# A change to a kernel

A Trainium2 kernel in Tile. Each change is traced through the code before it is run; then its result is given, and at the end why.

## The inputs

From the reference program:

~~~python
D_MODEL = 1024
BATCH = 1
SEQ = 1024
DEPTH = 1
DEC_BATCH = 8
DEC_SEQ = 4
PAST_LEN = 8192
PAGE_SIZE = 128
RET_HEADS = 4
RET_DK = 128
RET_DV = 128
RET_W = RET_HEADS * RET_DV
RET_CHUNK = 64
HG_HEADS = 4
HG_DK = 128
HG_DV = 128
HG_W = HG_HEADS * HG_DV
HG_CHUNK = 32
MIX_W = RET_W + HG_W
IN_W = 2 * RET_HEADS * RET_DK + 2 * RET_W + 2 * HG_HEADS * HG_DK + 2 * HG_W
N_MEM = 256
XA_HEADS = 4
XA_HD = D_MODEL // XA_HEADS
D_FF = -(-8 * D_MODEL // (3 * 256)) * 256
ROPE_BASE = 10000.0
EPS = 1e-6
kernel_name = 'hymba_retention_hgrn2_memxattn_step'
_first_inputs = setup_inputs
_narrow_inputs = setup_inputs
~~~

The reference program's inputs, by name, type and shape:

~~~text
x_prompt: float32 [1, 1024, 1024]
x_sample: float32 [8, 4, 1024]
mem_prompt: float32 [1, 256, 1024]
state_ret: float32 [1, 8, 4, 128, 128]
state_hgrn: float32 [1, 8, 4, 128, 128]
cache_mem_k: float32 [1, 8, 256, 4, 256]
cache_mem_v: float32 [1, 8, 256, 4, 256]
g_mix: float32 [1, 1024]
w_in: float32 [1, 1024, 4096]
ret_gain: float32 [1, 512]
hg_gain: float32 [1, 512]
hg_lb: float32 [2, 512]
w_out: float32 [1, 1024, 1024]
g_xa: float32 [1, 1024]
g_mem: float32 [1, 1024]
w_xq: float32 [1, 1024, 1024]
w_xk: float32 [1, 1024, 1024]
w_xv: float32 [1, 1024, 1024]
w_xo: float32 [1, 1024, 1024]
g_ffn: float32 [1, 1024]
w_gate: float32 [1, 1024, 2816]
w_up: float32 [1, 1024, 2816]
w_down: float32 [1, 2816, 1024]
g_final: float32 [1024]
~~~

## The kernel

This version passes the check below. Parts that the changes do not touch are left out, as marked.

~~~python
from contextlib import ExitStack
import numpy as np
import concourse.bass as bass
import concourse.tile as tile
from concourse import mybir
F32 = mybir.dt.float32
F32R = mybir.dt.float32r
U8 = mybir.dt.uint8
I32 = mybir.dt.int32
AF = mybir.ActivationFunctionType
ALU = mybir.AluOpType
AX = mybir.AxisListType
PSUM = bass.MemoryType.PSUM
DRAM = bass.MemoryType.DRAM
P = 128
D = 1024
KT = D // P
TP = 1024
TS = 32
T = TP + TS
GS = (slice(0, 384), slice(384, 768), slice(768, T))
GW = 384
HB = T // 4
BC = ((slice(0, HB), slice(HB, 2 * HB)), (slice(2 * HB, 3 * HB), slice(3 * HB, T)))
EB = ((0, 1, 6, 2, 3, 7, 4, 5), (6, 7, 0, 1, 2, 3, 4, 5))
PRODUCTS = (1, 2, 6, 4, 7, 5, 3)
NH = 4
NB = 8
NC = TP // P
DFF = 2816
FT = DFF // P
# ... lines 32 to 44 stand in the diff
class Item:
    def __init__(self, src, kt, xs, evac, cols=GS, start=None, end=None, l_eng="pool", k0=0):
        self.src, self.kt, self.xs, self.evac, self.cols = src, kt, xs, evac, cols
        self.start, self.end, self.l_eng, self.k0 = start, end, l_eng, k0
        self.ks = range(kt)
        self.pieces = 2
        self.wide = False
        self.steps = None
        self.side_by_side = 3
        self.dst = None
        self.before_last = None
    def prepare(self, n):
        while self.nstep < min(n, len(self.steps)):
            self.steps[self.nstep]()
            self.nstep += 1
    def stepwise(self, ks, steps, before=None):
        self.ks, self.steps, self.nstep = ks, steps, 0
        if before:
            before.before_last = self
def hymba_step(tc, a, outs):
    ctx = ExitStack()
    with ctx:
        ctx.enter_context(tc.manual_schedule())
        build(tc, ctx, a, outs)
def build(tc, ctx, a, outs):
    nc = tc.nc
    y_p, y_s, ret_p, hg_p, mk_o, mv_o, ret_s, hg_s = outs
    pe, act, dve, pool, sp = nc.tensor, nc.scalar, nc.vector, nc.gpsimd, nc.sync
    def newpool(name, bufs=1, stack=ctx, **kw):
# ... lines 74 to 78 left out
    tp = newpool("tp", bufs=2)
    gz = newpool("gz", bufs=2)
    bp = newpool("bp")
    dr = newpool("dr", space=DRAM)
# ... lines 83 to 87 left out
    def sm():
        return psum("sm", 3)
# ... lines 90 to 93 left out
    def tmp(nm):
        return gz.tile([P, GW], F32, name=nm, tag=nm)
    def act_tile(k):
        return ap_.tile([P, T], F32, name=f"a{k}", tag=f"a{k}")
    def btile(i, shape=None, dt=F32):
        return bp.tile(shape or [P, T], dt, name=f"b{i}", tag=f"b{i}")
    def xtile(which, k):
        return xp.tile([P, T], F32R, name=f"x{which}{k}", tag=f"x{which}{k}")
# ... lines 102 to 106 left out
    def drain(*gens):
        todo = list(gens) or list(sides)
        while any(s in sides for s in todo):
            tick()
    def side(gen):
        sides.append(gen)
        return gen
    wq = []
    wstate = {"raw": 0, "split": 0}
    raws, splits = {}, {}
    KH = KT // 2
    def halves(n):
        return [slice(lo, min(n, lo + KH)) for lo in range(0, n, KH)]
# ... lines 120 to 123 left out
    def w_load(src):
        t = wtile("wraw", src.shape[0] // P, F32)
        sp.dma_start(t, src.rearrange("(k p) m -> p k m", p=P))
        return t
    def w_raw():
        i = wstate["raw"]
        if i < len(wq):
# ... lines 131 to 133 left out
            for part in src:
                raws[i].append(w_load(part))
            wstate["raw"] += 1
    def split2(h_, l_, src, e):
        act.activation(h_, src, AF.Copy)
        e.tensor_tensor(l_, src, h_.bitcast(F32), op=ALU.subtract)
    def w_split():
        i = wstate["split"]
        if i < len(wq):
            it = wq[i]
            w = it.dst() if it.dst else None
            splits[i] = ([], [])
            for n_, (ks, raw) in enumerate(zip(halves(it.kt), raws.pop(i))):
                h_, l_ = [t[:, ks] for t in w] if w else [wtile(n, ks.stop - ks.start) for n in ("wh", "wl")]
                split2(h_, l_, raw, (pool, dve)[n_ % 2] if it.l_eng == "both" else pool if it.l_eng == "pool" else dve)
                splits[i][0].append(h_)
                splits[i][1].append(l_)
            wstate["split"] += 1
    def mms(out, pairs, first=True, last=True):
        n = 3 * len(pairs)
        i = 0
        for (lh, ll), (rh, rl) in pairs:
            for l_, r_ in ((lh, rh), (lh, rl), (ll, rh)):
                pe.matmul(out, l_, r_, start=(first and i == 0), stop=(last and i == n - 1))
                i += 1
# ... lines 159 to 161 left out
    def group(it, w, g, nxt=False):
        c = it.cols[g]
        pt = (ob if it.wide and g % 2 else mm)()[:, :c.stop - c.start]
        step = -(-it.kt // it.pieces)
        for lo in range(0, it.kt, step):
            end = lo + step >= it.kt
            mms(pt, pairs_of(it, w, c, it.ks[lo:lo + step]), first=(lo == 0), last=end)
# ... lines 169 to 176 left out
    def k_outer(it, w):
        banks = [f()[:, :c.stop - c.start] for f, c in zip((mm, ob, ob), it.cols[:it.side_by_side])]
        for n_, k in enumerate(it.ks):
            it.prepare(n_ + LEAD + 1)
            for pt, c in zip(banks, it.cols):
                mms(pt, pairs_of(it, w, c, (k,)), first=(n_ == 0), last=(n_ == it.kt - 1))
# ... lines 183 to 185 left out
        for g, pt in enumerate(banks):
# ... lines 187 to 190 left out
    def run(items):
        for it in items:
# ... lines 193 to 196 left out
            w = splits.pop(i)
# ... lines 198 to 209 left out
    ident = cst.tile([P, P], F32, name="ident")
# ... lines 211 to 215 left out
    qmask = [cst.tile([P, NB * 36], F32, name=f"qmask{i}") for i in range(2)]
# ... lines 217 to 223 left out
    rb = {"t": tp.tile([P, T], F32, name="rbc", tag="rbc", bufs=1)}
    def split_cols(dst, src, c, scale=None):
        xh, xl = dst
        if scale is None:
            act.activation(xh[:, c], src[:, c], AF.Copy)
            for e, cc in ((dve, slice(c.start, c.start + DVE_L)), (pool, slice(c.start + DVE_L, c.stop))):
                e.tensor_tensor(xl[:, cc], src[:, cc], xh[:, cc].bitcast(F32), op=ALU.subtract)
        else:
            act.activation(xh[:, c], src[:, c], AF.Copy, scale=scale)
            dve.scalar_tensor_tensor(xl[:, c], src[:, c], scale, xh[:, c].bitcast(F32), op0=ALU.mult, op1=ALU.subtract)
    def rstd_small(out, ss, n, scale=1.0 / D, eps=EPS):
        rows = out.shape[0]
        t = tp.tile([P, 16], F32, name="rs", tag="rs", bufs=3)
        dve.tensor_scalar(t[:rows, :n], ss, scale, eps, op0=ALU.mult, op1=ALU.add)
        pool.tensor_tensor(out, t[:rows, :n], nhalf[:rows, :n], op=ALU.pow)
    def bcast_cols(out, r, rows):
        pe.matmul(out, r.to_broadcast([rows, P]), ident[:rows, :rows], start=True, stop=True)
    def add_square(acc, x, c, first):
        if first:
            act.activation(acc[:, c], x[:, c], AF.Square)
        else:
            sq = tmp("sg")
            w = c.stop - c.start
            act.activation(sq[:, :w], x[:, c], AF.Square)
            pool.tensor_tensor(acc[:, c], acc[:, c], sq[:, :w], op=ALU.add)
    def rstd_bcast(acc, extra):
        st = sm()
        for i in range(9):
            rows = P if i < 8 else TS
            pe.matmul(st[:rows, i:i + 1], acc[:, i * P:i * P + rows], ones[:, 0:1], start=True, stop=True)
        r = tp.tile([P, 16], F32, name="rr", tag="rr", bufs=2)
        rstd_small(r[:, 0:8], st[:, 0:8], 8)
        rstd_small(r[:TS, 8:9], st[:TS, 8:9], 1)
        yield
        yield
        yield
        t = tp.tile([P, T], F32, name="rbc", tag="rbc", bufs=1)
        rb["t"] = t
        for j in range(3):
            lo, hi = j * 512, min(T, j * 512 + 512)
            pt = sm()
            for i in range(lo // P, -(-hi // P)):
                rows = min(P, T - i * P)
                bcast_cols(pt[:, i * P - lo:i * P - lo + rows], r[:rows, i:i + 1], rows)
            if extra == 1.0:
                dve.tensor_copy(t[:, lo:hi], pt[:, :hi - lo])
            else:
                dve.tensor_scalar(t[:, lo:hi], pt[:, :hi - lo], extra, None, op0=ALU.mult)
# ... lines 272 to 278 stand in the diff
    ret_ms = hw.tile([TS, NH, TS], F32, name="ret_ms")
    cols = hw.tile([P, 4, NH], F32, name="cols")
    lmask = hw.tile([P, len(HLEVELS), P], I32, name="lmask", tag="lmask")
    bsel = hw.tile([TS, NB], F32, name="bsel")
    def hwt(tag, shape=None, bufs=1, dt=F32):
        return hw.tile(shape or [P, T], dt, name=tag, tag=tag, bufs=bufs)
    def Qt(j):
        return hwt("Q") if j % 2 else btile(2)
    def Kt(j):
        return hwt("K") if j % 2 else btile(3)
    rope = []
    X = {"h": [xtile("h", k) for k in range(KT)], "l": [xtile("l", k) for k in range(KT)]}
    heads = {}
    def xs():
        return X["h"], X["l"]
    def w_in(col):
        return a["w_in"][0, :, col * P:(col + 1) * P]
    def own_rows(t):
        return t.rearrange("p (b x) -> p b x", x=36)[:, :, 0:4]
    def to_tokens(src, dst, parts, scale=None, sscale=None):
        kw = {} if scale is None else {"scale": scale}
        for half in parts:
            if half < 2:
                pt = sm()
                for c in range(4):
                    lo = half * 512 + c * P
                    pe.transpose(pt[:, c * P:(c + 1) * P], src[:, lo:lo + P], ident)
                act.activation(dst[:, half * 512:half * 512 + 512], pt, AF.Copy, **kw)
            else:
                pt = sm()
                pe.transpose(pt[:TS, :P], src[:, TP:T], ident)
                act.activation(dst[:TS, TP:TP + P], pt[:TS, :P], AF.Copy, **({} if sscale is None else {"scale": sscale}))
    def mix(j, q, att, atts, vtok, ktok, dec, decs, s0, s_out_p, s_out_s, eps):
        gate = heads[j]
        s0t = hwt("s0", [P, NB, P])
        sp.dma_start(s0t, s0.rearrange("b c e -> c b e"))
# ... lines 315 to 326 left out
        def outputs(half):
            po = ob()
            for c in range(4):
                cc = half * 4 + c
                dst = po[:, c * P:(c + 1) * P]
                pe.matmul(dst, att[:, cc * P:(cc + 1) * P], vtok[:, cc * P:(cc + 1) * P], start=True, stop=(cc == 0))
                if cc:
                    pe.matmul(dst, q[:, cc * P:(cc + 1) * P], S[:, cc - 1], start=False, stop=True)
            return po.rearrange("p (c e) -> p c e", c=4)
        def norm1(po, n, rows):
            on = hwt("on", [P, 4, P], bufs=2)
            act.activation(on[:rows, :n], po, AF.Square)
            s_ = tp.tile([P, 4], F32, name="oss", tag="oss", bufs=3)
            dve.tensor_reduce(s_[:rows, :n], on[:rows, :n], axis=AX.X, op=ALU.add)
            r = tp.tile([P, 4], F32, name="orr", tag="orr", bufs=3)
            rstd_small(r[:rows, :n], s_[:rows, :n], n, 1.0 / P, eps(rows))
            return on, r
        def norm2(po, n, rows, on, r):
            dve.tensor_tensor(on[:rows, :n], po, r[:rows, :n].unsqueeze(2).to_broadcast([rows, n, P]), op=ALU.mult)
        def back(on, n, rows, lo):
            pt = sm()
            for c in range(n):
                pe.transpose(pt[:, c * P:c * P + rows], on[:rows, c], ident[:rows, :rows])
# ... lines 350 to 352 left out
        pool.tensor_copy(own_rows(qm), q[:, TP:T].rearrange("p (b t) -> p b t", t=4))
# ... lines 354 to 365 left out
        sp.dma_start(s_out_p, S[:, NC - 1])
# ... lines 367 to 369 left out
        pe.matmul(pso[:TS, :P], atts, vtok[:TS, TP:TP + P], start=True, stop=False)
        for b in range(NB):
            pe.matmul(pso[:TS, :P], qm[:, b * 32:b * 32 + 32], s0t[:, b], start=False, stop=(b == NB - 1))
# ... lines 373 to 375 left out
        for half in range(2):
            vx = hwt("vx", [TS, 4, P])
            dve.tensor_tensor(vx, vtok[:TS, TP:TP + P].unsqueeze(1).to_broadcast([TS, 4, P]),
                              bsel[:, half * 4:half * 4 + 4].unsqueeze(2).to_broadcast([TS, 4, P]), op=ALU.mult)
# ... lines 380 to 383 left out
            pe.matmul(u, ktok[:TS, TP:TP + P], vx.rearrange("p b e -> p (b e)"), start=True, stop=True)
            if half == 0:
                back(ns[0], 1, TS, TP)
# ... lines 387 to 390 left out
        sp.dma_start(s_out_s.rearrange("b c e -> c b e"), s0t)
    def hgrn_chain(h, t):
# ... lines 393 to 401 left out
        for half in range(2):
            pt = sm()
            for c in range(4):
                cs = slice((half * 4 + c) * P, (half * 4 + c + 1) * P)
                pe.matmul(pt[:, c * P:(c + 1) * P], kk[:, cs], q[:, cs], start=True, stop=True)
            dve.tensor_tensor(att[:, half * 512:half * 512 + 512].rearrange("p (c t) -> p c t", c=4),
                              pt.rearrange("p (c t) -> p c t", c=4),
                              ident.unsqueeze(1).to_broadcast([P, 4, P]), op=ALU.mult)
        pt = sm()
        pe.matmul(pt[:TS, :TS], kk[:, TP:T], q[:, TP:T], start=True, stop=True)
        dve.tensor_tensor(q, q, f1, op=ALU.mult)
        dve.tensor_tensor(atts, pt[:TS, :TS], ident[:TS, :TS], op=ALU.mult)
# ... lines 414 to 416 left out
        while n <= 64:
            W = T if n <= 2 else TP
# ... lines 419 to 422 left out
            pt = sm()
# ... lines 424 to 434 left out
            if n <= 2:
                pts = sm()
                b0 = TP // (2 * n)
                pe.matmul(pts[:TS, :16], kk[:, TP:T], q2[:, b0:nb, 1, :], start=True, stop=True)
            fv = fn[:, off:off + W // n].rearrange("p (b two) -> p b two", two=2)
            pool.tensor_tensor(k2[:, :, 0, :], k2[:, :, 0, :], fv[:, :, 1:2].to_broadcast([P, nb, n]), op=ALU.mult)
            dve.tensor_tensor(q2[:, :, 1, :], q2[:, :, 1, :], fv[:, :, 0:1].to_broadcast([P, nb, n]), op=ALU.mult)
            noff = 0 if n == 1 else off + (T if n <= 4 else TP) // n
# ... lines 443 to 447 left out
            elif n == 32:
                a4 = att.rearrange("p (c i two n) -> p c i two n", i=2, two=2, n=32)
                p4 = pt.rearrange("p (c i n) -> p c i n", i=2, n=32)
                act.activation(a4[0:32, :, 0, 1, :], p4[0:32, :, 0, :], AF.Copy)
                act.activation(a4[64:96, :, 1, 1, :], p4[0:32, :, 1, :], AF.Copy)
            else:
                act.activation(att.rearrange("p (c two n) -> p c two n", two=2, n=64)[0:64, :, 1, :],
                               pt[0:64].rearrange("p (c n) -> p c n", n=64), AF.Copy)
# ... lines 456 to 459 left out
            if n == 2:
                f4s = f2[:, noff + TP // 4:noff + T // 4]
# ... lines 462 to 468 left out
        yield from mix(4 + h, q, att, atts, vtok, ktok, lambda c: fdec[:, c:c + 1], lambda b: f4s[:, b:b + 1],
                       a["state_hgrn"][0, :, h], hg_p[0, 0, h], hg_s[0, :, h], lambda rows: EPS)
    def ret_chain(h, t):
# ... lines 472 to 485 left out
        for half in range(2):
            pt = sm()
            for c in range(4):
                cs = slice((half * 4 + c) * P, (half * 4 + c + 1) * P)
                pe.matmul(pt[:, c * P:(c + 1) * P], kk[:, cs], q[:, cs], start=True, stop=True)
            dve.tensor_tensor(att[:, half * 512:half * 512 + 512].rearrange("p (c t) -> p c t", c=4),
                              pt.rearrange("p (c t) -> p c t", c=4),
                              ret_m[:, h].unsqueeze(1).to_broadcast([P, 4, P]), op=ALU.mult)
            yield
        pt = sm()
        pe.matmul(pt[:TS, :TS], kk[:, TP:T], q[:, TP:T], start=True, stop=True)
        dve.tensor_tensor(atts, pt[:TS, :TS], ret_ms[:, h], op=ALU.mult)
        yield from mix(h, q, att, atts, vtok, ktok, lambda c: g_h ** P, lambda b: g_h ** 4,
# ... lines 499 to 502 left out
    def gate_item(j):
# ... lines 504 to 506 left out
        def ev(pt, g):
            w, c = width(g), GS[g]
            z, s = tmp("z"), tmp("sg")
# ... lines 510 to 519 left out
    def hgrn_items(h):
# ... lines 521 to 523 left out
        def ev_q(pt, g):
            w, c = width(g), GS[g]
            z, s = tmp("z"), tmp("sg")
# ... lines 527 to 531 left out
        def ev_f(pt, g):
            w, c = width(g), GS[g]
            z, s = tmp("z"), tmp("sg")
# ... lines 535 to 543 left out
        order[-1].end = lambda: (drain_heads(), side(hgrn_chain(h, t)))
        return order
    def ret_items(h):
        t = {}
        def rot_item(col, nm, alloc):
            def start():
                t[nm] = alloc()
            def ev(pt, g):
                w, c = width(g), GS[g]
                s, z = tmp("sg"), tmp("z")
                act.activation(s[0:64, :w], pt[64:128], AF.Copy)
                act.activation(s[64:128, :w], pt[0:64], AF.Copy)
                dve.tensor_tensor(z[:, :w], pt, rope[0][:, c], op=ALU.mult)
                pool.tensor_tensor(s[:, :w], s[:, :w], rope[1][:, c], op=ALU.mult)
                pool.tensor_tensor(t[nm][:, c], z[:, :w], s[:, :w], op=ALU.add)
            return Item(w_in(col), KT, xs, ev, start=start)
        def last_chain():
            for n_, _ in enumerate(ret_chain(h, t)):
                for _ in range(1 + PAUSES.get(n_, 1)):
                    yield
        iv = v_item(8 + h, t, lambda: (drain_heads(), side(ret_chain(h, t) if h < NH - 1 else last_chain())))
        iq, ik = rot_item(h, "q", lambda: Qt(h)), rot_item(4 + h, "k", lambda: Kt(h))
        return [gate_item(h), iq, ik, iv] if h < NH - 1 else [iq, ik, iv, gate_item(h)]
    def drain_heads():
        drain()
    mix_items = [it for h in range(NH) for it in hgrn_items(h)] + [it for h in range(NH) for it in ret_items(h)]
# ... lines 570 to 575 left out
    def load_x(i):
        if i < 8:
            sp.dma_start(xt[i], a["x_prompt"][0, i * P:(i + 1) * P])
        else:
            sp.dma_start(xt[8][:TS], a["x_sample"].rearrange("b t d -> (b t) d"))
# ... lines 581 to 586 left out
    def put_gains(i):
# ... lines 588 to 590 left out
        pe.transpose(g_ps[:, 0:n], gts[i], ident[:n, :n])
        dve.tensor_copy(gains[:, lo:lo + n], g_ps[:, 0:n])
    GO = (2, 0, 1)
    act.dma_start(ident, a["c_ident"])
# ... lines 595 to 607 left out
    act.activation(lw[:, 0, 0:1], ones[:, 0:1], AF.Exp)
# ... lines 609 to 613 left out
    ss = tp.tile([P, 16], F32, name="ss", tag="ss", bufs=1)
    rx = tp.tile([P, 16], F32, name="rr", tag="rr", bufs=2)
    junk = [hwt("S", [P, D]), hwt("s0", [P, D])]
    def x_unit(g, k):
        c = GS[g]
        w = width(g)
        pt = (sm if k % 2 else ob)()[:, :w]
        for i, rows in tiles_of(g):
            lo = i * P - c.start
            pe.transpose(pt[:, lo:lo + rows], xt[i][:rows, k * P:(k + 1) * P], ident[:rows, :rows])
        act.activation(X["h"][k][:, c], pt, AF.Copy, scale=gain("g_mix", k))
        if k % 2:
            act.activation(xraw[k][:, c], pt, AF.Copy)
        else:
            dve.tensor_copy(xraw[k][:, c], pt)
        dve.scalar_tensor_tensor(X["l"][k][:, c], pt, gain("g_mix", k), X["h"][k][:, c].bitcast(F32), op0=ALU.mult, op1=ALU.subtract)
    def x_squares(i, rows):
        if i % 2:
            act.activation(junk[0][:rows], xt[i][:rows], AF.Square, accum_out=ss[:rows, i:i + 1])
        else:
            dve.scalar_tensor_tensor(junk[1][:rows], xt[i][:rows], 1.0, xt[i][:rows], op0=ALU.mult, op1=ALU.mult, accum_out=ss[:rows, i:i + 1])
# ... lines 635 to 637 left out
        pt = ub()
# ... lines 639 to 641 left out
    def lower_bound():
# ... lines 643 to 645 left out
        dve.tensor_tensor(lw[:, 1], lb0, lw[:, 0], op=ALU.subtract)
        dve.tensor_tensor(lw[:, 2], lb1, lw[:, 0], op=ALU.subtract)
        act.activation(lw[:, 1:3], lw[:, 1:3], AF.Exp)
        act.activation(lw[:, 0, 0:1], ones[:, 0:1], AF.Sigmoid)
        dve.tensor_tensor(lw[:, 3], lw[:, 1], lw[:, 2], op=ALU.add)
        dve.reciprocal(lw[:, 3], lw[:, 3])
# ... lines 652 to 662 left out
    first = mix_items[:2]
    w_first = []
    for it in first:
        it.start()
    banks = None
    def first_mms(j, g, k):
        mms(banks[j], pairs_of(first[j], w_first[j], GS[g], (k,)), first=(k == 0), last=(k == KT - 1))
    for n_, (g, k) in enumerate(xunits):
        if n_ + AHEAD < len(xunits):
            x_unit(*xunits[n_ + AHEAD])
        if k == 0:
            banks = [mm()[:, :width(g)] for _ in first]
        if n_ == 0:
            w_first.append(splits.pop(0))
        first_mms(0, g, k)
        if n_ < W1:
            if n_ == W1 - 1:
                w_split()
                w_first.append(splits.pop(1))
# ... lines 682 to 694 left out
        if k == KT - 1:
            first[0].evac(banks[0], g)
# ... lines 697 to 700 left out
            first[1].evac(banks[1], g)
        if n_ == KT:
            w_raw()
            w_raw()
            for t, n in ((lmask, "c_lmask"), (bsel, "c_bsel")):
                sp.dma_start(t, a[n])
    w_raw()
    done[0] = 2
    for k in (4, 5, 6, 7, 0, 1, 2, 3):
        sp.dma_start(xT_d[k], xraw[k])
    rope += [btile(0), btile(1)]
    for t, n in ((ret_m, "c_ret_m"), (ret_ms, "c_ret_ms"), (cols, "c_cols"), (rope[0], "c_cos"), (rope[1], "c_sin")):
        sp.dma_start(t, a[n])
# ... lines 714 to 720 left out
    def mem_load():
        mT = [btile(4, [P, 4, NMEM]), btile(5, [P, 4, NMEM])]
        kvs["mT"] = mT
        mss = tp.tile([P, 4], F32, name="mss", bufs=1)
        for c in range(2):
            for i in range(2):
                mtok = hwt("lmask", [P, 512])
                sp.dma_start(mtok, a["mem_prompt"][0, i * P:(i + 1) * P, c * 512:(c + 1) * 512])
                yield
                yield
                pt = sm()
                for k in range(4):
                    pe.transpose(pt[:, k * P:(k + 1) * P], mtok[:, k * P:(k + 1) * P], ident)
                dve.tensor_copy(mT[c][:, :, i * P:(i + 1) * P], pt.rearrange("p (k t) -> p k t", k=4))
                act.activation(mtok, mtok, AF.Square, accum_out=mss[:, 2 * c + i:2 * c + i + 1])
                yield
        dve.tensor_tensor(mss[:, 0:2], mss[:, 0:2], mss[:, 2:4], op=ALU.add)
        mr = tp.tile([P, 2], F32, name="mr", bufs=1)
        rstd_small(mr, mss[:, 0:2], 2)
        kvs["mr"] = mr
    def mem_split():
        hh, ll = [[xtile(w_, k) for w_ in "hl"] for k in (3, 2)]
        kvs["memh"], kvs["meml"] = ([x[:, :4 * NMEM].rearrange("p (k t) -> p k t", k=4) for x in xx] for xx in (hh, ll))
        pt = sm()
        for i in range(2):
            bcast_cols(pt[:, i * P:(i + 1) * P], kvs["mr"][:, i:i + 1], P)
        kvs["rbm"] = tp.tile([P, T], F32, name="rbc", tag="rbc", bufs=1)
        dve.tensor_copy(kvs["rbm"][:, :NMEM], pt[:, :NMEM])
        kvs["k32"] = [btile(i, [P, 4, NMEM]) for i in range(2)]
        kvs["vh"] = [btile(2, [P, D], F32R), btile(3, [P, D], F32R)]
    def mem_split_k(k):
        src = kvs["mT"][k // 4][:, k % 4]
        h_, l_ = kvs["memh"][k // 4][:, k % 4], kvs["meml"][k // 4][:, k % 4]
        act.activation(h_, src, AF.Copy, scale=gain("g_mem", k))
        dve.scalar_tensor_tensor(l_, src, gain("g_mem", k), h_.bitcast(F32), op0=ALU.mult, op1=ALU.subtract)
    def k32(m):
        return kvs["k32"][m // 4][:, m % 4]
    def kv_proj_item(wname, m, is_k, l_eng):
        def ev(pt, g):
            if is_k:
                t32 = k32(m)
            else:
                t32 = tmp("sg")[:, :NMEM]
            dve.tensor_tensor(t32, pt, kvs["rbm"][:, :NMEM], op=ALU.mult)
            def rest():
                yield
                tt = sm()[:, :NMEM]
                for i in range(2):
                    pe.transpose(tt[:, i * P:(i + 1) * P], t32[:, i * P:(i + 1) * P], ident)
                st = tmp("z")[:, :NMEM]
                act.activation(st, tt, AF.Copy)
                ms = slice(m * P, (m + 1) * P)
                if not is_k:
                    for i in range(2):
                        act.activation(kvs["vh"][i][:, ms], tt[:, i * P:(i + 1) * P], AF.Copy)
                        dve.tensor_tensor(kvs["vl"][i][:, ms], tt[:, i * P:(i + 1) * P], kvs["vh"][i][:, ms].bitcast(F32), op=ALU.subtract)
                out = mk_o if is_k else mv_o
                yield
                sp.dma_start(out[0, 0].rearrange("(i p) h d -> p i (h d)", p=P)[:, :, ms], st.rearrange("p (i e) -> p i e", i=2))
            side(rest())
        def start():
            if m == 0 and is_k:
                mem_split()
            if m == 0 and not is_k:
                kvs["vl"] = [btile(4, [P, D], F32R), btile(5, [P, D], F32R)]
        def mem_xs():
            return ([kvs[w_][k // 4][:, k % 4] for k in range(KT)] for w_ in ("memh", "meml"))
        it = Item(a[wname][0, :, m * P:(m + 1) * P], KT, mem_xs, ev, cols=(slice(0, NMEM),), l_eng=l_eng, start=start)
# ... lines 789 to 793 left out
    def residual_item(wname, st, m, ks, last, order=ORD, cols=GS):
        def ev(pt, g):
            c = cols[g]
            x = st["x"][m]
            dve.tensor_tensor(x[:, c], pt, x[:, c], op=ALU.add)
            if last:
                add_square(st["acc"], x, c, m == order[0])
        def end():
            if last and "after" in st:
                st["after"](m)
        rows = slice(ks.start * P, ks.stop * P)
# ... lines 805 to 812 left out
    q32 = {}
    def xq_item(m):
        def start():
            q32[m] = act_tile(m)
        def ev(pt, g):
            dve.tensor_tensor(q32[m][:, GS[g]], pt, rb["t"][:, GS[g]], op=ALU.mult)
# ... lines 819 to 826 left out
    for h in range(1, NH):
        if h == NH - 1:
            side(rope_scale())
        run(mix_items[4 * h:4 * h + 4])
    for h in range(NH):
        if h == 1:
            side(mem_load())
        run(mix_items[16 + 4 * h:16 + 4 * h + 4])
    def new_operands():
        X.update({w_: [None] * KT for w_ in "hl"})
    def split_k(k, src):
        X["h"][k], X["l"][k] = xtile("h", k), xtile("l", k)
        split_cols((X["h"][k], X["l"][k]), src, slice(0, T))
    def reload(m, src_d, st):
        st["x"][m] = act_tile(m)
        sp.dma_start(st["x"][m], src_d[m])
    def split_o(k):
        split_k(k, heads[k])
    def split_heads():
        for i in range(6):
            yield
        for k in ORD[:6]:
            split_o(k)
            yield
            yield
            yield
            reload(k, xT_d, st_c)
            yield
    new_operands()
    side(split_heads())
    run(k_items)
    run(v_items)
    drain()
# ... lines 860 to 871 stand in the diff
    st_c["after"] = after_c
    nothing = lambda: None
    c_items[0].stepwise(ORD, [nothing] * 6 + [lambda k=k: split_o(k) for k in ORD[6:]] + [lambda k=k: reload(k, xT_d, st_c) for k in ORD[6:]])
    c_items[-1].ks = ORD
    new_x = {w_: [None] * KT for w_ in "hl"}
    def split_next(k, src, scale):
        new_x["h"][k], new_x["l"][k] = xtile("h", k), xtile("l", k)
# ... lines 879 to 928 stand in the diff
        e = kv.tile([P, n, NMEM], F32, name="e", tag=tag, bufs=bufs)
        s_ = tp.tile([P, 2], F32, name="sme", bufs=3)
        for i in range(n):
            act.activation(e[:rows, i], pt[:, i], AF.Exp, bias=nm[:rows, i:i + 1], accum_out=s_[:rows, i:i + 1])
        return e, s_
    def div_rows(e, s_, n, rows=P):
        r = tp.tile([P, 2], F32, name="smr", bufs=3)
        dve.reciprocal(r[:rows, :n], s_[:rows, :n])
        for i in range(n):
            act.activation(e[:rows, i], e[:rows, i], AF.Copy, scale=r[:rows, i:i + 1])
    def attend(h):
        es, phl = {}, {}
        def stage_a(it):
            pt = sm()
            for tt in range(2):
                ts = slice(it * 256 + tt * P, it * 256 + (tt + 1) * P)
                for e_ in range(2):
                    pe.matmul(pt[:, tt * NMEM:(tt + 1) * NMEM], q32[2 * h + e_][:, ts], k32(2 * h + e_), start=(e_ == 0), stop=(e_ == 1))
            es[it] = exp_rows(pt.rearrange("p (t m) -> p t m", t=2), 2)
        def stage_n(it):
            div_rows(*es[it], 2)
        def stage_b(it):
            e = es.pop(it)[0]
            pt = ob()
            for tt in range(2):
                for i in range(2):
                    pe.transpose(pt[:, i * 256 + tt * P:i * 256 + (tt + 1) * P], e[:, tt, i * P:(i + 1) * P], ident)
            ph = kv.tile([P, 2, 256], F32R, name="ph", tag="ph", bufs=2)
            pl = kv.tile([P, 2, 256], F32R, name="pl", tag="pl", bufs=2)
            p3 = pt.rearrange("p (i t) -> p i t", i=2)
            act.activation(ph, p3, AF.Copy)
            dve.tensor_tensor(pl, p3, ph.bitcast(F32), op=ALU.subtract)
            phl[it] = (ph, pl)
        def stage_c(it):
            ph, pl = phl.pop(it)
            po = ub()
            for e_ in range(2):
                es_ = slice((2 * h + e_) * P, (2 * h + e_ + 1) * P)
                mms(po[:, e_ * 256:(e_ + 1) * 256], [((kvs["vh"][i][:, es_], kvs["vl"][i][:, es_]), (ph[:, i], pl[:, i])) for i in range(2)])
            for e_ in range(2):
                act.activation(q32[2 * h + e_][:, it * 256:(it + 1) * 256], po[:, e_ * 256:(e_ + 1) * 256], AF.Copy)
        for ops in ("a0", "n0a1", "b0", "n1a2", "c0", "b1", "n2a3", "c1", "b2", "n3c2", "b3", "c3"):
            for n_ in range(0, len(ops), 2):
# ... lines 972 to 1055 stand in the diff
            tick()
    def rstd_later(st, extra):
        yield
# ... lines 1059 to 1064 stand in the diff
        new_o["h"][k], new_o["l"][k] = xtile("h", k), xtile("l", k)
        split_cols((new_o["h"][k], new_o["l"][k]), q32[k], slice(0, T))
    ea_items[0].stepwise(range(4), [lambda k=k: split_attended(k) for k in range(4)] + [lambda m=m: reload(m, x1_d, st_e) for m in range(3)], xq_items[-1])
    ea_items[0].side_by_side = 2
    for h in range(NH):
        run(xq_items[2 * h:2 * h + 2])
        ready[0] = min(h + 1, NH - 1)
# ... lines 1072 to 1078 stand in the diff
    reload(3, x1_d, st_e)
    ready[0] = NH
    def split_later():
        for k in range(4, KT):
            while min(finished.values()) <= k // 2:
                yield
            split_attended(k)
            yield
            reload(k, x1_d, st_e)
    side(split_later())
    run(ea_items[1:])
    drain()
    kv_ctx.close()
    ff = newpool("ff", reuse_waits="tile")
    x2 = st_e["x"]
    acc = tp.tile([P, T], F32, name="rbc", tag="rbc", bufs=1)
    st_e["acc"] = acc
    p_d = dr.tile([FT, P, T], F32, name="p_d")
    def slot(nm, dt=F32R):
        if nm[0] == "n":
            return ff.tile([P, T], dt, name=nm, tag=nm)
        return btile(int(nm[1]), None, dt) if nm[0] == "b" else xp.tile([P, T], dt, name=f"x{nm}", tag=f"x{nm}")
    XSLOT = ((("n0", "n1"), ("n2", "n3"), ("n4", "n5"), ("b0", "b1"), ("b2", "b3"), ("b4", "b5"), ("h0", "l0")),
             tuple((f"h{i}", f"l{i}") for i in range(1, 8)))
    XB, held = [None, None], [False]
# ... lines 1104 to 1106 left out
    def x_rstd(b):
        n, w = 6, HB // 3
        bc = slice(2 * HB * b, 2 * HB * (b + 1))
        st = sm()
        for i in range(n):
            pe.matmul(st[:w, i:i + 1], acc[:, bc.start + i * w:bc.start + (i + 1) * w], ones[:, 0:1], start=True, stop=True)
        r = tp.tile([P, 16], F32, name="rr", tag="rr", bufs=2)
        rstd_small(r[:w, :n], st[:w, :n], n)
        yield
        yield
        for h in range(2):
            pt = sm()
# ... lines 1119 to 1121 left out
            if h:
                act.activation(acc[:, c], pt[:, :HB], AF.Copy)
# ... lines 1124 to 1126 left out
    def normed(dst, k, c, fast):
        if fast:
            dve.scalar_tensor_tensor(dst, x2[k][:, c], gain("g_ffn", k), acc[:, c], op0=ALU.mult, op1=ALU.mult)
        else:
            act.activation(dst, x2[k][:, c], AF.Copy, scale=gain("g_ffn", k))
            pool.tensor_tensor(dst, dst, acc[:, c], op=ALU.mult)
    def x_first(ready_):
        yield from x_rstd(0)
        while not ready_():
            yield
        XB[0] = [[quarters(slot(nm)) for nm in pair] for pair in XSLOT[0]]
        srcs = {}
        def load(q):
            srcs[q] = ff.tile([P, 4 * HB], F32, name="sil", tag=f"sil{q % 2}")
            for j in range(2):
                normed(srcs[q][:, 2 * HB * j:2 * HB * (j + 1)], q + NQ * j, slice(0, 2 * HB), j == 0)
        load(0)
        yield
        for q in range(NQ):
            while not held[0] and (q >= HOLD or done[0] >= freed + EB_FREE):
                yield
            if q + 1 < NQ:
                load(q + 1)
                yield
            src = quarters(srcs.pop(q))
            b11, b12, b21, b22 = (src[:, i] for i in range(4))
            t = ff.tile([P, 2 * HB], F32, name="pt", tag=f"pt{q % 2}")
            t1, t2, t3, t4 = t[:, :HB], t[:, HB:], b12, b11
            dve.tensor_tensor(t1, b12, b11, op=ALU.subtract)
            dve.tensor_tensor(t2, b22, t1, op=ALU.subtract)
            pool.tensor_tensor(t3, b22, b12, op=ALU.subtract)
            for n_, x in enumerate((b11, b21, t2, t4, t3, t1, b22)):
                if n_ == 3:
                    dve.tensor_tensor(t4, t2, b21, op=ALU.subtract)
# ... lines 1161 to 1163 left out
    def x_second():
        XB[1] = []
        c1, c2 = BC[1]
        pairs = (slice(0, 2), slice(2, NQ))
        def scratch(nm):
            return quarters(slot(nm, F32))
        def out(x, e, nms=None):
            h_, l_ = (quarters(slot(nm)) for nm in (nms or XSLOT[1][len(XB[1])]))
            for qs in pairs:
                split2(h_[:, qs], l_[:, qs], x[:, qs], e)
            XB[1].append((h_, l_))
        def diff(out_, x, y):
            for qs in pairs:
                dve.tensor_tensor(out_[:, qs], x[:, qs], y[:, qs], op=ALU.subtract)
        b11, b21, b12, b22, t1, t2 = (scratch(nm) for nm in ("h5", "l7", "l5", "h6", "l6", "h7"))
# ... lines 1179 to 1190 left out
        diff(t2, b22, t1)
        out(t2, dve)
        yield
        t4 = t2
        diff(t4, t2, b21)
# ... lines 1196 to 1203 left out
        h_, l_ = (quarters(slot(nm)) for nm in ("h6", "l6"))
# ... lines 1205 to 1210 left out
        XB[1].append((h_, l_))
# ... lines 1212 to 1214 left out
    def unit_prep(entries):
# ... lines 1216 to 1218 left out
        for n_ in range(len(entries)):
# ... lines 1220 to 1222 left out
            for n, src in enumerate((a11, a12, s2, a22, s3, s1, s4)):
                wops[i] = [wtile(w_, NQ) for w_ in ("wh", "wl")]
                split2(*wops[i], src, (dve, pool)[n in (1, 5)])
                if n == 0:
                    dve.tensor_tensor(s1, a21, a22, op=ALU.add)
                    dve.tensor_tensor(s2, s1, a11, op=ALU.subtract)
                if n == 2:
                    pool.tensor_tensor(s3, a11, a21, op=ALU.subtract)
                if n == 3:
                    pool.tensor_tensor(s4, a12, s2, op=ALU.subtract)
# ... lines 1233 to 1237 left out
    class Unit:
# ... lines 1239 to 1250 left out
        def result(self, b, i, x, y):
            dst = quarters(sil[b])[:, i]
            if self.is_gate:
                dve.tensor_tensor(dst, x, y, op=ALU.add)
                act.activation(dst, dst, AF.Silu)
            else:
                t = self.v[b][:, HB:]
                dve.tensor_tensor(t, x, y, op=ALU.add)
                if self.direct:
                    side(self.rest(b, i, t, dst))
                else:
                    pool.tensor_tensor(dst, t, dst, op=ALU.mult)
        def rest(self, b, i, t, dst):
            dve.tensor_tensor(dst, t, dst, op=ALU.mult)
            h_, l_ = self.direct[i // 2]()
            split2(h_[:, BC[b][i % 2]], l_[:, BC[b][i % 2]], dst, dve)
            yield
        def post(self, no, b):
            pt = self.banks[b]
            if no == 1:
                self.t[b], self.u[b] = tmp("z")[:, :HB], tmp("sg")[:, :HB]
                self.v[b] = ff.tile([P, 2 * HB], F32, name="pt", tag=f"pt{b}")
                act.activation(self.t[b], pt, AF.Copy)
            elif no == 6:
                dve.tensor_tensor(self.u[b], pt, self.t[b], op=ALU.add)
            elif no == 4:
                dve.tensor_tensor(self.v[b][:, :HB], self.u[b], pt, op=ALU.subtract)
# ... lines 1278 to 1289 left out
        def store(self, b, i):
# ... lines 1291 to 1293 left out
            def out():
                yield
                sp.dma_start(p_d[self.f + i][:, 2 * b * HB:2 * (b + 1) * HB], src)
            side(out())
    def run_units(entries, prep, at=None):
        i = 0
        for n_, u in enumerate(entries):
# ... lines 1301 to 1303 left out
            for n, no in enumerate(PRODUCTS):
                while len(XB[1] or ()) < min(n + 2, len(PRODUCTS)):
                    next(x1, None)
                w = wops.pop(i)
                for b in range(2):
                    mms(u.bank(b), [((w[0][:, q], w[1][:, q]), (XB[b][n][0][:, q], XB[b][n][1][:, q])) for q in range(NQ)])
# ... lines 1310 to 1321 left out
    pX = [{"h": {}, "l": {}} for _ in FPARTS]
# ... lines 1323 to 1328 left out
    def p_raw(n, i):
        t = slot(STAGE[nstage[0] % len(STAGE)], F32)
        nstage[0] += 1
        sp.dma_start(t, p_d[FPARTS[n][i]])
# ... lines 1333 to 1346 left out
    def p_load(n):
        k = len(FPARTS[n])
        raw = [p_raw(n, i) for i in range(len(STAGE))]
        for _ in range(8):
            yield
        for i in range(k):
# ... lines 1353 to 1356 left out
            if len(raw) < k:
                raw.append(p_raw(n, len(raw)))
            yield
    ups[-1].direct = [lambda i=i: p_operand(0, 4 + i) for i in range(2)]
    def down_item(n, m):
        fs = FPARTS[n]
        ms = slice(m * P, (m + 1) * P)
        def ev(pt, g):
            dve.tensor_tensor(x2[m][:, GS[g]], pt, x2[m][:, GS[g]], op=ALU.add)
        def start():
            if m == 0 and n + 1 < len(FPARTS):
                side(p_load(n + 1))
# ... lines 1369 to 1371 left out
    last = downs[-1]
    nf = len(FPARTS[-1])
    def resident(m):
        def dst():
            names = SETS[0][10:12] if m == 2 else SETS[0][2 * (m - 3):2 * (m - 2)]
            return [slot(nm)[:, :nf * P].rearrange("p (k m) -> p k m", k=nf) for nm in names]
        return dst
    for m in range(2, KT):
        last[m].dst = resident(m)
        last[m].l_eng = "dve" if m % 2 else "pool"
# ... lines 1382 to 1384 left out
    x0 = side(x_first(lambda: done[0] >= freed))
    prep = unit_prep(entries)
    def first_weights():
        while wstate["raw"] < len(wq):
            yield
        next(prep)
    side(first_weights())
# ... lines 1392 to 1398 left out
    for _ in rstd:
        pass
    x1 = x_second()
    def at_last():
        side(p_first())
# ... lines 1404 to 1409 left out
    def all_prep():
        yield from prep
# ... lines 1412 to 1419 left out
    def y_tile():
        nm = yslots[yn[0] % len(yslots)]
        yn[0] += 1
        return slot(nm, F32)[:, :D]
    class Out:
# ... lines 1425 to 1442 left out
        def store(self):
# ... lines 1444 to 1450 left out
            dst = y_p[0, t0:t0 + rows] if self.i < 8 else y_s.rearrange("b t d -> (b t) d")
# ... lines 1452 to 1503 left out
def shape_constants():
# ... lines 1505 to 1529 left out
    for i, n in enumerate(HLEVELS):
        t = np.arange(P).reshape(-1, 2, n)[:, 1].reshape(-1)
        blk = t // (2 * n)
# ... lines 1533 to 1552 left out
~~~

## The check

Each version is built for the chip and then run in the instruction-level simulator with its race detector on. The run must end, and the outputs must be finite and agree with the reference within bounds. A version can fail by a data race, a semaphore race, a deadlock, NaN or inf, wrong values, a read of memory that it has not written, or a refusal by the build. The simulator fills memory that was never written with NaN and refuses most reads of bytes that still belong to an earlier tile. Tile gives a tile its slot at its first write; tiles of one tag take their slots in the order in which the code first writes them, while other ready work may be reordered; a deadlock over slots is found when the kernel is built.

## Change 1, to the kernel above

~~~diff
--- before.py
+++ after.py
@@ -32,13 +32,13 @@
 NMEM = 256
 EPS = 1e-6
 XA = 6
+KTB = 12
+KLEAD = 2
 PAUSES = {1: 2, 8: 2, 9: 2, 14: 0, 15: 0, 16: 0, 17: 0}
 LEAD = 3
-QB = 5
 LEADW = 3
 HOLD = 3
 EB_FREE = 5
-LEADS = 6
 DVE_L = 672
 W1 = 4
 HLEVELS = (1, 2, 4, 8, 16)
@@ -272,7 +272,6 @@
             yield
     xT_d = dr.tile([KT, P, T], F32, name="xT_d")
     x1_d = dr.tile([KT, P, T], F32, name="x1_d")
-    qs_d = dr.tile([NH, TS, NMEM], F32, name="qs_d")
     hw_ctx = ExitStack()
     hw = newpool("hw", stack=hw_ctx)
     ret_m = hw.tile([P, NH, P], F32, name="ret_m")
@@ -860,12 +859,6 @@
     hw_ctx.close()
     kv_ctx = ExitStack()
     kv = newpool("kv", stack=kv_ctx, reuse_waits="tile")
-    sct = kv.tile([P, 2, P], F32, name="sct")
-    masked = [kv.tile([P, NB * 36], F32R, name=f"masked{i}") for i in range(4)]
-    zero = tmp("z")[:, :NB * 36]
-    pool.memset(zero, 0.0)
-    for m in masked:
-        act.activation(m, zero, AF.Copy)
     def after_c(m):
         sp.dma_start(x1_d[m], st_c["x"][m])
     st_c["acc"] = tp.tile([P, T], F32, name="rbc", tag="rbc", bufs=1)
@@ -879,50 +872,29 @@
         split_cols((new_x["h"][k], new_x["l"][k]), src, slice(0, T), scale)
     xq_items[0].stepwise(ORD, [lambda k=k: split_next(k, st_c["x"][k], gain("g_xa", k)) for k in ORD], c_items[-1])
     run(c_items)
-    def sample_q(h):
-        pt = sm()
-        for e in range(2):
-            pe.transpose(pt[:TS, e * P:(e + 1) * P], q32[2 * h + e][:, TP:T], ident)
-        qt = tmp("z")[:TS, :NMEM]
-        dve.tensor_copy(qt, pt[:TS, :NMEM])
-        sp.dma_start(qs_d[h], qt)
-    def sample_scores(h):
-        qbs, kbs = {}, {}
+    keyT, kstate = {}, {"made": 0, "used": 0}
+    def sample_keys():
+        kbs = {}
         def load(n):
-            b, t2 = n // 2, n % 2
-            if b < NB:
-                if t2 == 0:
-                    kbs[b] = kv.tile([P, 2, NMEM], F32, name="kb", bufs=3)
-                    sp.dma_start(kbs[b], a["cache_mem_k"][0, b, :, h].rearrange("(i p) d -> p i d", p=P))
-                qbs[n] = kv.tile([P, 2, NMEM], F32, name="qb", bufs=QB)
-                sp.dma_start(qbs[n], qs_d[h, 2 * n:2 * n + 2].unsqueeze(0).to_broadcast([P, 2, NMEM]))
-        yield
-        sample_q(h)
-        yield
-        for n in range(QB - 1):
+            if n < NH * NB:
+                kbs[n] = kv.tile([P, 2, NMEM], F32, name="kb", bufs=KLEAD + 1)
+                sp.dma_start(kbs[n], a["cache_mem_k"][0, n % NB, :, n // NB].rearrange("(i p) d -> p i d", p=P))
+        for n in range(KLEAD):
             load(n)
-        for i in range(LEADS):
-            yield
-        pend = []
-        for n in range(2 * NB):
-            load(n + QB - 1)
-            qb, kb = qbs.pop(n), kbs[n // 2]
-            c0 = h * TS + n * 2
-            for pr, dst in pend:
-                act.activation(pr, pr, AF.Copy, accum_out=dst)
-            pend = []
-            for i in range(2):
-                for t in range(2):
-                    dst = sct[:, i, c0 + t:c0 + t + 1]
-                    if i and t:
-                        pr = tmp("z")[:, :NMEM]
-                        pool.tensor_tensor(pr, kb[:, i], qb[:, t], op=ALU.mult)
-                        pend.append((pr, dst))
-                    else:
-                        dve.scalar_tensor_tensor(tmp("sg")[:, :NMEM], kb[:, i], 1.0, qb[:, t], op0=ALU.mult, op1=ALU.mult, accum_out=dst)
-            yield
-        for pr, dst in pend:
-            act.activation(pr, pr, AF.Copy, accum_out=dst)
+            yield
+        for n in range(NH * NB):
+            while kstate["made"] - kstate["used"] >= KTB:
+                yield
+            load(n + KLEAD)
+            pt = sm()
+            kb = kbs.pop(n)
+            for e_ in range(2):
+                for i in range(2):
+                    pe.transpose(pt[:, (2 * e_ + i) * P:(2 * e_ + i + 1) * P], kb[:, i, e_ * P:(e_ + 1) * P], ident)
+            keyT[n] = kv.tile([P, 2, NMEM], F32, name="keyT", bufs=KTB)
+            act.activation(keyT[n], pt.rearrange("p (e m) -> p e m", e=2), AF.Copy)
+            kstate["made"] += 1
+            yield
     def exp_rows(pt, n, rows=P, tag="e", bufs=2):
         nm = tp.tile([P, 2], F32, name="nm", bufs=3)
         dve.tensor_reduce(nm[:rows, :n], pt, axis=AX.X, op=ALU.max, negate=True)
@@ -972,84 +944,65 @@
                 {"a": stage_a, "n": stage_n, "b": stage_b, "c": stage_c}[ops[n_]](int(ops[n_ + 1]))
             yield
             yield
-    def sample_out(h):
-        vbs = {}
-        tag, bufs = ("qb", QB) if h == NH - 1 else ("vb", 2)
-        def load(b):
-            if b < NB:
-                vbs[b] = kv.tile([P, 2, NMEM], F32, name="vb", tag=tag, bufs=bufs)
-                sp.dma_start(vbs[b], a["cache_mem_v"][0, b, :, h].rearrange("(i p) d -> p i d", p=P))
-        if h < NH - 1:
-            for b in range(bufs):
-                load(b)
-        while finished["k"] <= h:
-            yield
-        for i in range(3):
-            yield
-        pt = sm()[:, :NMEM]
-        for i in range(2):
-            pe.transpose(pt[:TS, i * P:(i + 1) * P], sct[:, i, h * TS:(h + 1) * TS], ident)
-        e, s_ = exp_rows(pt[:TS].rearrange("p (i m) -> p i m", i=1), 1, TS, "vbh", 4)
-        if h == NH - 1:
-            for b in range(bufs):
-                load(b)
-        yield
-        div_rows(e, s_, 1, TS)
-        yield
-        yield
-        pt = sm()[:, :2 * TS]
-        for i in range(2):
-            pe.transpose(pt[:, i * TS:(i + 1) * TS], e[:TS, 0, i * P:(i + 1) * P], ident[:TS, :TS])
-        for i in range(2):
-            p3 = pt[:, i * TS:(i + 1) * TS].rearrange("p (b t) -> p b t", t=4)
-            act.activation(own_rows(masked[i]), p3, AF.Copy)
-            dve.tensor_tensor(own_rows(masked[2 + i]), p3, own_rows(masked[i]).bitcast(F32), op=ALU.subtract)
-        yield
-        so_ = sm()[:TS, :NMEM]
-        rate = 2 if h == NH - 1 else 1
-        lag = rate + 1
-        split = {}
-        for n in range(2 * NB + lag):
-            if n < 2 * NB:
-                b, i = n // 2, n % 2
-                if i == 0:
-                    load(b + bufs)
-                vh = kv.tile([P, NMEM], F32R, name="vbh", tag="vbh", bufs=4)
-                vl = kv.tile([P, NMEM], F32R, name="vbl", bufs=4)
-                act.activation(vh, vbs[b][:, i], AF.Copy)
-                (dve if rate == 2 and i else pool).tensor_tensor(vl, vbs[b][:, i], vh.bitcast(F32), op=ALU.subtract)
-                split[n] = (vh, vl)
-            if n >= lag:
-                u = n - lag
-                bs = slice(u // 2 * TS, u // 2 * TS + TS)
-                mms(so_, [((masked[u % 2][:, bs], masked[2 + u % 2][:, bs]), split.pop(u))], first=(u == 0), last=(u == 2 * NB - 1))
-            if n % rate == rate - 1:
-                yield
-        so32 = tmp("z")[:TS, :NMEM]
-        dve.tensor_copy(so32, so_)
-        yield
-        yield
-        pt = sm()[:, :2 * TS]
+    vbs = {}
+    def load_values(h):
+        for b in range(NB):
+            vbs[h, b] = kv.tile([P, 2, NMEM], F32, name="vb", bufs=NB)
+            sp.dma_start(vbs[h, b], a["cache_mem_v"][0, b, :, h].rearrange("(i p) d -> p i d", p=P))
+    def sample_attend(h):
+        while queried[0] <= h or kstate["made"] < (h + 1) * NB:
+            yield
+        yield
+        st = sm()
+        for blk in range(2):
+            for e_ in range(2):
+                for j in range(4):
+                    pe.matmul(st[32 * j:32 * j + 32, blk * NMEM:(blk + 1) * NMEM], q32[2 * h + e_][:, TP:T],
+                              keyT[h * NB + 4 * blk + j][:, e_], start=(e_ == 0), stop=(e_ == 1))
+        e, s_ = exp_rows(st.rearrange("p (b m) -> p b m", b=2), 2, P, "es", 1)
+        kstate["used"] += NB
+        yield
+        div_rows(e, s_, 2)
+        yield
+        pt = sm()
+        for blk in range(2):
+            for i in range(2):
+                n = 2 * blk + i
+                pe.transpose(pt[:, n * P:(n + 1) * P], e[:, blk, i * P:(i + 1) * P], ident)
+        pT = kv.tile([P, 512], F32, name="pT", bufs=1)
+        dve.tensor_copy(pT, pt)
+        yield
+        so_ = sm()
+        for blk in range(2):
+            for i in range(2):
+                n = 2 * blk + i
+                for j in range(4):
+                    pe.matmul(so_[32 * j:32 * j + 32, blk * NMEM:(blk + 1) * NMEM], pT[:, n * P + 32 * j:n * P + 32 * j + 32],
+                              vbs[h, 4 * blk + j][:, i], start=(i == 0), stop=(i == 1))
+        so32 = kv.tile([P, 2, NMEM], F32, name="so32", bufs=1)
+        act.activation(so32, so_.rearrange("p (b d) -> p b d", b=2), AF.Copy)
+        yield
+        if h + 1 < NH:
+            load_values(h + 1)
+        yield
+        pt = sm()
         for e_ in range(2):
-            pe.transpose(pt[:, e_ * TS:(e_ + 1) * TS], so32[:, e_ * P:(e_ + 1) * P], ident[:TS, :TS])
+            for blk in range(2):
+                n = 2 * e_ + blk
+                pe.transpose(pt[:, n * P:(n + 1) * P], so32[:, blk, e_ * P:(e_ + 1) * P], ident)
         for e_ in range(2):
-            dve.tensor_copy(q32[2 * h + e_][:, TP:T], pt[:, e_ * TS:(e_ + 1) * TS])
-    ready, queried, finished = [0], [0], {"a": 0, "k": 0, "s": 0}
+            own = pt[:, 224 * e_:224 * e_ + 288].rearrange("p (b x) -> p b x", x=36)[:, :, 32 * e_:32 * e_ + 4]
+            dve.tensor_copy(q32[2 * h + e_][:, TP:T].rearrange("p (b t) -> p b t", t=4), own)
+    ready, queried, finished = [0], [0], {"a": 0, "s": 0}
     def attend_all():
         for h in range(NH):
             while ready[0] <= h:
                 yield
             yield from attend(h)
             finished["a"] = h + 1
-    def scores_all():
-        for h in range(NH):
-            while queried[0] <= h:
-                yield
-            yield from sample_scores(h)
-            finished["k"] = h + 1
     def sample_all():
         for h in range(NH):
-            yield from sample_out(h)
+            yield from sample_attend(h)
             finished["s"] = h + 1
     def attended(h):
         while min(finished.values()) <= h:
@@ -1059,6 +1012,8 @@
         yield from rstd_bcast(st["acc"], extra)
     X.update(new_x)
     side(rstd_later(st_c, 1.0 / 16.0))
+    load_values(0)
+    side(sample_keys())
     new_o = {w_: [None] * KT for w_ in "hl"}
     def split_attended(k):
         attended(k // 2)
@@ -1072,7 +1027,6 @@
         queried[0] = h + 1
         if h == 0:
             side(attend_all())
-            side(scores_all())
             side(sample_all())
     X.update(new_o)
     run(ea_items[:1])
~~~

### Trace

1. Hunks, in order.
   - Constants: `KTB = 12` and `KLEAD = 2` arrive. `QB` and `LEADS` go.
   - DRAM scratch `qs_d` goes.
   - `sct`, the four `masked` tiles and their zeroing go.
   - `sample_q` and `sample_scores` give way to `sample_keys`, with tags `kb` (3) and `keyT` (12) and an `sm` bank.
   - `sample_out` gives way to `load_values` (tag `vb`, 8 slots) and `sample_attend` (tags `es`, `pT`, `so32`, one slot each, three `sm` banks and a fourth for the way back).
   - `finished` loses `"k"`, and `scores_all` goes.
   - `load_values(0)` and `side(sample_keys())` are added after `rstd_later`.

2. `kb` slots. The prologue loads n=0 and 1. Trip 0 calls `load(2)`, so slots 0, 1 and 2 are full, and then the transposes read `kbs.pop(0)`. Trip 1 calls `load(3)`, which reuses the slot of n=0; its four transposes were traced a trip earlier, so the write gets a WAR wait on them. Trip 15 loads 17 over 14. Trip 31 calls `load(33)`, which `if n < NH * NB` skips. Three slots suffice.

3. Key layout. `kb[:, i, d]` holds key 128i+p. The transpose puts d of block e_ on partitions at columns `(2 * e_ + i) * P`. Through `"p (e m) -> p e m"`, m = 128i+p, so `keyT[n][:, e_]` is [128 d, 256 keys]. n//NB is the head and n%NB the batch; the reader indexes `h * NB + 4 * blk + j`, which agrees. The four transposes fill 512 columns, exactly one bank.

4. Can the `keyT` ring stall? It holds 12. Head 0 needs made >= 8, and the producer runs to 12. After the score matmuls are traced, `kstate["used"] += NB` gives 8, so made may reach 20. Head 1 needs 16, head 2 needs 24 with used 16 (limit 28), and head 3 needs 32 with used 24 (limit 36). Key 12 takes the slot of key 0 only when made-used < 12, hence after key 0's readers have been traced. There is no cycle.

5. Score matmuls. The lhsT `q32[..][:, TP:T]` is [128, 32] F32 and the rhs is [128, 256] F32. The output is 32 partitions starting at 0, 32, 64 or 96, 256 columns wide. TensorE reads SBUF and writes fp32 PSUM, and the Trainium skill's page on TensorE allows outputs placed at `32j:32j+32`.
   Do the starts destroy sums? Order for blk=0: e_=0 with start on four quadrants, then e_=1 without it. Each start clears bits only in its own bank × quadrant. For blk=1, starts clear the bits of columns 0:256 too, but those sums are finished and the PSUM page says data stays. The e_=1 pass finds its bits set and adds. All 128 rows × 512 columns are written before `exp_rows`, so no NaN is read.
   Do different column tiles in one bank collide? That page quotes the vendor that column tiles may access one bank on disjoint partitions; only different row tiles may not. Here every K is 128.

6. Softmax. Row 32j+t of block blk is token t against batch 4blk+j. Rows of foreign tokens are ordinary finite scores, each with its own maximum and sum. `exp_rows(..., 2, P, "es", 1)` writes e[:, 0] and e[:, 1] in full, and `div_rows(e, s_, 2)` scales both. The one `es` slot is next taken a head later, after its transposes have been traced. For `sme` (3 slots), attend holds one and the sample path one across a single yield, so no live tile is displaced.

7. Value matmuls. The transpose of `e[:, blk, i*P:...]` fills pT columns n*128 + (32j+t) with keys on partitions. The lhsT `pT[:, n * P + 32 * j : ... + 32]` is [128 keys, 32 tokens], and the rhs `vbs[h, 4 * blk + j][:, i]` holds the same keys 128i+p. i=0 starts and i=1 accumulates, by quadrant as in step 5. All 128 × 512 are written, then `act.activation(so32, ...)` evacuates them.

8. Value buffers. `load_values(0)` fills eight slots. `load_values(h + 1)` runs a yield after head h's value matmuls, so each overwrite waits on readers already traced. At h=3 it is skipped. The first DMA into the memory of the closed `hw` pool is after `hw_ctx.close()`, and `kv` is opened with `reuse_waits="tile"`, so those bytes carry waits.

9. Extraction. After the last transposes, token t of batch b=4blk+j lies at 256e_ + 128blk + 32j + t = 256e_ + 32b + t. Wanted is t = 4b..4b+3, that is 256e_ + 36b + 0..3.
   For e_=0 the slice is 0:288 with x in 0:4, giving 36b. For e_=1 the slice is 224:512 with x in 32:36, giving 224+36b+32 = 256+36b. b=7 ends at 512, inside the bank, and 288/36 = 8. The destination `q32[...][:, TP:T]` viewed as 8×4 matches. The odd-looking 224 is correct.

10. Who writes q32 first? `queried[0] = h + 1` follows `run(xq_items[2h:2h+2])`, and `queried[0] <= h` holds the consumer until then. q32 already carries rstd/16, so the scale is kept. `stage_a` and `stage_c` touch columns 0:1024, and the sample path only 1024:1056. `split_attended` waits through `min(finished.values())`, which includes `"s"`.

11. Liveness for `split_attended(0..3)`. These need heads 0 and 1 while the last xq item runs. queried is then at least 3 and `ready` is 3, so both can finish, and `sample_keys` is ticked in the same list. `drain()` precedes `kv_ctx.close()`. Removed `qs_d` took its DRAM round trip with it, and no printed reader remains. Nor does any printed line still read `sct`, `masked`, `QB` or `LEADS`. Lines left out cannot be checked.

12. PSUM. Each `sm()` tile of the new code is filled and evacuated inside one step. The old `so_` stayed open over many yields, so pressure on the three slots falls.

13. Space. Old kv: sct 1 KiB, masked 4.5, kb 6, qb 10, vb 4, vbh 4, vbl 4, e 4, ph and pl 8, about 45.5 KiB. New: keyT 24, kb 6, vb 16, es/pT/so32 6, e 4, ph and pl 8, about 64 KiB. That is growth of some 18.5 KiB per partition. Beside it stand x tiles 66, a tiles 33, b tiles 24.75, gz 6 and rbc about 4.1 KiB. The weight pool depths are left out, so the total cannot be formed. About 70 KiB would remain for kv, constants and weights, which is a real risk but not a shown fault.

14. Weighing. Indices, rings, accumulation flags and ordering all close. The riskiest new access is the diagonal read of `pt`, closed by 224+36b+32 = 256+36b. The remaining doubt is a build refusal for SBUF space after the 18.5 KiB growth, which the printed lines cannot establish. The forecast is that the version passes.

Verdict before the run: it passes the check (chance of passing: 70 in 100).

### Result

The version was refused by the build.

~~~text
ValueError: Not enough space for pool "kv" with 64 kb per partition, max_allocated=0 in MemoryType.SB. There was 45.90625 kb per partition left
  Pool allocated at kernel.py:74
  line 1504, in kernel: hymba_step(tc, aps, outs)
  line 66, in hymba_step: with ctx:
~~~

## Trying a fix

The build asks 64 KiB per partition for pool `kv` and finds 45.90625 KiB, so 18.09375 KiB must go. Step 13 added up the same 64, but its estimate of about 70 KiB left was wrong. The new rings dominate: `keyT` has 12 slots of 2 KiB, `vb` has 8, `kb` has 3, and `es`, `pT` and `so32` take 2 KiB each; `e`, `ph` and `pl` make the other 12. Change 1 set this off with `KTB = 12`, `bufs=NB` and the separate tags. The scores of one head need 8 `keyT` slots, so that ring cannot shrink alone. The value products use four batches per `blk`, so four `vb` slots serve; `pT` can follow `e` in its slot, and halves of `so32` fit `tmp("z")`. That gives 16 + 6 + 8 + 2 + 12 = 44 KiB.

~~~diff
--- before.py
+++ after.py
@@ -33,5 +33,5 @@
 EPS = 1e-6
 XA = 6
-KTB = 12
+KTB = 8
 KLEAD = 2
 PAUSES = {1: 2, 8: 2, 9: 2, 14: 0, 15: 0, 16: 0, 17: 0}
@@ -946,8 +946,8 @@
             yield
     vbs = {}
-    def load_values(h):
-        for b in range(NB):
-            vbs[h, b] = kv.tile([P, 2, NMEM], F32, name="vb", bufs=NB)
-            sp.dma_start(vbs[h, b], a["cache_mem_v"][0, b, :, h].rearrange("(i p) d -> p i d", p=P))
+    def load_values(g):
+        for n in range(4 * g, 4 * g + 4):
+            vbs[n] = kv.tile([P, 2, NMEM], F32, name="vb", bufs=4)
+            sp.dma_start(vbs[n], a["cache_mem_v"][0, n % NB, :, n // NB].rearrange("(i p) d -> p i d", p=P))
     def sample_attend(h):
         while queried[0] <= h or kstate["made"] < (h + 1) * NB:
@@ -970,25 +970,27 @@
                 n = 2 * blk + i
                 pe.transpose(pt[:, n * P:(n + 1) * P], e[:, blk, i * P:(i + 1) * P], ident)
-        pT = kv.tile([P, 512], F32, name="pT", bufs=1)
+        pT = kv.tile([P, 512], F32, name="pT", tag="es", bufs=1)
         dve.tensor_copy(pT, pt)
         yield
-        so_ = sm()
+        so32 = []
         for blk in range(2):
+            so_ = sm()[:, :NMEM]
             for i in range(2):
                 n = 2 * blk + i
                 for j in range(4):
-                    pe.matmul(so_[32 * j:32 * j + 32, blk * NMEM:(blk + 1) * NMEM], pT[:, n * P + 32 * j:n * P + 32 * j + 32],
-                              vbs[h, 4 * blk + j][:, i], start=(i == 0), stop=(i == 1))
-        so32 = kv.tile([P, 2, NMEM], F32, name="so32", bufs=1)
-        act.activation(so32, so_.rearrange("p (b d) -> p b d", b=2), AF.Copy)
-        yield
-        if h + 1 < NH:
-            load_values(h + 1)
-        yield
+                    pe.matmul(so_[32 * j:32 * j + 32], pT[:, n * P + 32 * j:n * P + 32 * j + 32],
+                              vbs[h * NB + 4 * blk + j][:, i], start=(i == 0), stop=(i == 1))
+            so32.append(tmp("z")[:, :NMEM])
+            act.activation(so32[blk], so_, AF.Copy)
+            yield
+            if 2 * h + blk + 1 < 2 * NH:
+                load_values(2 * h + blk + 1)
+            yield
+            yield
         pt = sm()
         for e_ in range(2):
             for blk in range(2):
                 n = 2 * e_ + blk
-                pe.transpose(pt[:, n * P:(n + 1) * P], so32[:, blk, e_ * P:(e_ + 1) * P], ident)
+                pe.transpose(pt[:, n * P:(n + 1) * P], so32[blk][:, e_ * P:(e_ + 1) * P], ident)
         for e_ in range(2):
             own = pt[:, 224 * e_:224 * e_ + 288].rearrange("p (b x) -> p b x", x=36)[:, :, 32 * e_:32 * e_ + 4]
~~~

Pool `kv` falls to 44 KiB against 45.90625. Each `vb` group is loaded after the products that read the previous group are traced, and `pT` is written after the transposes of `e`, so neither ring closes a cycle. Eight `keyT` slots hold one head. Both `z` slots are held over some yields; no printed code of this phase takes `z`, though left-out lines might. Another risk is a later pool or a fault that the refusal hid. Chance of passing: 80 in 100.

The patched version passed the check.

The run confirms that 44 KiB fits and that no second fault shows; it was not made on a chip. The patch cures the fault and keeps the batched attention. It gives up the four-key lead and loading a head's eight value tiles at once. No hunk was tested alone. The try calls "about 70 KiB left" wrong against 45.90625, but step 13 meant room for `kv`, constants and weights together.

## Why change 1 failed

The rule comes from the message: all slots of a pool are reserved together, and their sum has to fit in what the other open pools leave. Before the change, `kv` took step 13's 45.5 KiB, only 0.40625 KiB below that limit. That fit kept the earlier version clear of this refusal. With the other pools unchanged, growth of `kv` by more than that margin is refused, however sound the order in which its rings are used.

On a chip. The build refuses this version, so no program exists and nothing reaches a chip.

The trace in hindsight. Step 13 went wrong, and step 14 rests on it. It had both right sums, 45.5 and 64, then wrote "the total cannot be formed" and left it as "a real risk but not a shown fault".

A bound on the room was available. The x, a and b tiles, `gz` and `rbc` take 66 + 33 + 24.75 + 6 + 4.125 = 133.875 KiB, which leaves about 74, not 70, of the 208 that the Trainium skill's page on SBUF gives. `ident` and `qmask` take 2.75. Around `first_mms` the splits of two items are held together, two halves each, so at least four `wh` and four `wl` tiles of 2 KiB: 16. `raws` holds two halves before a split: 4. At most 51.375 KiB then remains, less than 64, whatever the hidden depths are.

The trace's layouts and accumulation flags held, in steps 3, 5 and 9. The patched version keeps the quadrant matmuls and the diagonal read.

To carry over. When a change enlarges a pool, bound the rest from below by the tiles that printed code must hold at once, even if some pool depths are hidden, and compare the total with the usable SBUF per partition. A total above it shows a refusal; a total below it does not show that the build accepts, since the hidden pools may take more.
